# A change to a kernel

A Trainium2 kernel in raw Bass. Each change is traced through the code before it is run; then its result is given, and at the end why.

## The inputs

From the reference program:

~~~python
D_MODEL = 1024
BATCH = 1
SEQ = 512
DEPTH = 1
D_MIX = D_MODEL
HEAD_DIM = 64
N_Q_HEADS = 8
N_KV_HEADS = 2
Q_PER_KV = N_Q_HEADS // N_KV_HEADS
D_ATTN = N_Q_HEADS * HEAD_DIM
D_CONV = D_MIX - D_ATTN
CONV_WIDTH = 31
WINDOW = 128
BLOCK = 128
N_BUCKETS = 32
MAX_EXACT = N_BUCKETS // 2
MAX_DISTANCE = 128
D_FF = int(math.ceil(8 * D_MODEL / 3 / 256) * 256)
EPS = 1e-6
D_Q = N_Q_HEADS * HEAD_DIM
D_KV = N_KV_HEADS * HEAD_DIM
D_IN = D_Q + 2 * D_KV + 2 * D_CONV
A_GROUPS = 4
A_GROUP_DIM = 128
A_WIDTH = A_GROUPS * A_GROUP_DIM
CHUNK = 128
N_HEADS = 4
HEAD_DIM_2 = 128
B_WIDTH = N_HEADS * HEAD_DIM_2
KV_LATENT = 256
ROT_DIM = HEAD_DIM_2 // 4
IDX_HEADS = 4
IDX_DIM = 64
IDX_ROT = IDX_DIM // 4
TOPK_MAX = 256
Q_BLOCK = 128
ROPE_THETA = 500000.0
N_BRANCHES = 2
PEER_HEADS = 8
PEER_KEY_DIM = 256
PEER_HALF = PEER_KEY_DIM // 2
N_KEYS = 128
N_EXPERTS = N_KEYS * N_KEYS
PEER_TOPK = 16
PEER_BLOCK = 128
IN_WIDTH = sum(SPLITS)
_drawn_inputs = setup_inputs
def setup_inputs(seed=0):
    out = dict(first_inputs(seed))
    for name, value in second_inputs(seed + 1).items():
        if name != "x":
            out[name + "_2"] = value
    return out
def setup_inputs(seed=0):
    import zlib
    import numpy as np
    out = dict(_drawn_inputs(seed))
    spreads = {}
    factors = {'conv_ln_b': 3.159,
     'attn_sinks': 7.174,
     'norm1_g_2': 5.615,
     'v_norm_g_2': 25.198,
     'v_norm_b_2': 24.584,
     'spatial_b_2': 2.785,
     'kv_norm_g_2': 8.0,
     'q_norm_g_2': 8.0,
     'k_norm_g_2': 8.0,
     'norm2_g_2': 56.396}
    for name, (base, spread) in spreads.items():
        noise = np.random.default_rng([zlib.crc32(name.encode()), seed]).standard_normal(out[name].shape)
        drawn = base * np.exp(spread * noise) if base else spread * noise
        out[name] = __import__('jax').numpy.asarray(drawn.astype(out[name].dtype))
    for name, factor in factors.items():
        out[name] = (out[name] * factor).astype(out[name].dtype)
    return out
~~~

## The kernel

This version passes the check below. Parts that the changes do not touch are left out, as marked.

~~~python
import math
from contextlib import ExitStack
import numpy as np
import concourse.bass as bass
from concourse import mybir
F32 = mybir.dt.float32
F32R = mybir.dt.float32r
I32 = mybir.dt.int32
U32 = mybir.dt.uint32
ALU = mybir.AluOpType
ACT = mybir.ActivationFunctionType
AX_X = mybir.AxisListType.X
P = 128
T = 512
# ... lines 15 to 44 left out
TOK4 = 4
NFOUR = TD // TOK4
TSCAT = P
FIRST_FOUR = TSCAT // TOK4
# ... lines 49 to 75 left out
RING = 2
def fours_of(x):
    b = x - FIRST_GATE_UP
    if not 0 <= b < GATE_UPS:
        return range(0)
    fours = NFOUR - FIRST_FOUR
    return range(FIRST_FOUR + b * fours // GATE_UPS, FIRST_FOUR + (b + 1) * fours // GATE_UPS)
def rows_until(slot):
    ups = NEXP - FIRST_GATE_UP
    after = min(slot, GATE_UPS) + max(min(slot, ups) - GATE_UPS, 0)
# ... lines 86 to 106 left out
def block_pair_kernel(nc, A, onehot_rows, inv_freq, out):
    ctx = ExitStack()
    with ctx:
        def sb(name, shape, dt=F32, scope=ctx):
            return scope.enter_context(nc.sbuf_tensor(name, shape, dt))
        sems = {}
        def s(name):
            if name not in sems:
                sems[name] = ctx.enter_context(nc.semaphore(name))
            return sems[name]
        banks = [ctx.enter_context(nc.psum_tensor(f"bank{b}", [P, 512], F32)) for b in range(8)]
        number = {}
        def bank_of(key):
            return banks[number[key] % 8]
        def wait_full(eng, key):
            n = number[key]
            eng.wait_ge(s(f"full{n % 8}"), n // 8 + 1)
            return banks[n % 8]
        def wait_read(eng, key):
            n = number[key]
            eng.wait_ge(s(f"free{n % 8}"), n // 8 + 1)
        def frees(key):
            return s(f"free{number[key] % 8}")
        units = []
        unit_at = {}
        def unit(key, k, n, parts):
            unit_at[key] = len(units)
            units.append((k, n, parts))
# ... lines 135 to 222 left out
        xn = sb("xn", [P, RING, T])
# ... lines 224 to 234 left out
        vec_col, at = {}, 0
# ... lines 236 to 257 left out
        tap_diag = [tile[:, a, m * P:(m + 1) * P] for tile in (xn, cln) for a in range(2) for m in range(4)]
# ... lines 259 to 296 left out
        gvb = pflat[:, 0:1024].rearrange("p (a n) -> p a n", a=2)
        wsr = pflat[:, 1024:1536].rearrange("p (g n) -> p g n", g=GR)
        bsb = pflat[:, 1536:2048].rearrange("p (g n) -> p g n", g=GR)
        yflat = y[:, :, :].rearrange("p a b -> p (a b)")
        qk = yflat[:, 0:NT * 5 * P].rearrange("p (t h d) -> p t h d", t=NT, h=5)
        qi = yflat[:, NT * 5 * P:NT * 5 * P + NT * 6 * HD].rearrange("p (t h d) -> p t h d", t=NT, h=6)
        xnflat = xn[:, :, :].rearrange("p a n -> p (a n)")
        isc = [causal[:, :], isc1[:, :], xnflat[:, 0:3 * P], xnflat[:, 3 * P:7 * P]]
        kwT = rl[0:68, 1, :]
        yN = y[:, :, :].rearrange("p (t a) n -> p t (a n)", t=NT)
        junk = sq[:, :, :].rearrange("p a n -> p (a n)")
        half_sum, row_sum, half_mean, y_root, y_rec, h_sum, h_root, h_rec = (rst[:, i, :] for i in range(8))
        HALF = T // 2
        def half_of_tokens(half):
            return slice(half * HALF, half * HALF + HALF)
        def tiles_of(half):
            return (2 * half, 2 * half + 1)
        vflat = vga[:, :, :].rearrange("p a n -> p (a n)")
        att = [vflat[:, at:at + 4 * (b + 1) * P].rearrange("p (h n) -> p h n", h=4)
               for b, at in enumerate((0, 4 * P, 0, 0))]
        cnT = sq
        def rt_angle(f):
            return rt[:, f * P:f * P + NT * NROT]
        css, kss, vsum, vss = st2[:, 0:4], st2[:, 4:24], st2[:, 24:28], st2[:, 28:32]
        crs, krs, vrs, nmean = st2[:, 32:36], st2[:, 36:56], st2[:, 56:60], st2[:, 60:64]
        amax, ansum, arec = ([st2[:, at + 16 * b:at + 4 + 16 * b] for b in range(2)] for at in (64, 68, 72))
        vmean = st2[:, 76:80]
        late = ctx.enter_context(ExitStack())
        ac = sb("ac", [P, NAC, TD], F32, late)
        gidx = sb("gidx", [P, HS], U32, late)
        ggate = sb("ggate", [P, HS], F32, late)
        gdot = sb("gdot", [P, HS], F32, late)
        x_nat = sb("x_nat", [P, D], F32, late)
        with ExitStack() as sc:
            skn = sb("skn", [P, 2 * PH, P], F32, sc)
            skT = sb("skT", [P, 2 * PH, P], F32, sc)
            qq = sb("qq", [P, 2, T], F32, sc)
            subs = sb("subs", [P, 4, NT, P], F32, sc)
            wk = sb("wk", [P, NT, 2 * P], F32, sc)
            cand = sb("cand", [P, NT, NSUM], F32, sc)
            stop = sb("stop", [P, NT, 2 * PH, SEL], F32, sc)
            itop = sb("itop", [P, NT, 2 * PH, SEL], U32, sc)
            itf = sb("itf", [P, PH, 2 * NT, SEL], F32, sc)
            best = sb("best", [P, NT, PH, SEL], F32, sc)
            bpos = sb("bpos", [P, NT, PH, SEL], U32, sc)
            bits = sb("bits", [P, 2, 5, NT * SEL], U32, sc)
            bitf = sb("bitf", [P, 2, 5, NT * SEL], F32, sc)
            bdif = sb("bdif", [P, 2, 2, NT * SEL], F32, sc)
            bhf = sb("bhf", [P, PH, 2, NT, SEL], F32, sc)
            hot = sb("hot", [P, 2, 2 * NT, SEL, SEL], F32, sc)
            sel = sb("sel", [P, 3, NT, HS], F32, sc)
            bsum = sb("bsum", [P, NT * PH], F32, sc)
        ijcol, ghigh = sq, rt
        iota16 = iota128[:, 0:SEL]
        gd = nc.dram_tensor("gate_matrices", (NEXP, P, TSTAY), F32).ap()
        ad = nc.dram_tensor("activations", (NEXP, P, TD), F32).ap()
        with ExitStack() as sc:
            sb("below_kept", [P, 2, NEXP, GTOK], F32, sc)
            kept = sb("kept", [P, NKEPT, TD], F32, sc)
            ar = sb("ar", [P, NAG, TD], F32, sc)
            gr = sb("gr", [P, NAG, TSTAY], F32, sc)
        with ExitStack() as sc:
            Gs = sb("Gs", [P, 2, NEXP, GTOK], F32, sc)
            hots = sb("hots", [P, NQ, 2, TOK4, P], F32R, sc)
# ... lines 361 to 366 stand in the diff
        LOW_BY_DVE = unit_at[("u", FIRST_GATE_UP)]
        NORM_LOWS = [unit_at[key] + j for key in (("wg", 0), ("ci", 0), ("wq", 0)) for j in (1, 2)]
        BESIDE_TAPS = [u for u in range(unit_at[("ca", CC - 1)] + 1)
                       if u not in (unit_at[("q", 1)], unit_at[("q", 3)], unit_at[("cg", 3)], unit_at[("ca", 3)])]
        TAPS_PER_UNIT = 5
        def wait_low(eng, u):
            if u in BESIDE_TAPS:
                eng.wait_ge(s("w_beside"), BESIDE_TAPS.index(u) + 1)
            elif u in NORM_LOWS:
                eng.wait_ge(s("w_norm"), NORM_LOWS.index(u) + 1)
            elif u < LOW_BY_DVE:
                eng.wait_ge(s("w_lo"), sum(n not in BESIDE_TAPS and n not in NORM_LOWS for n in range(u + 1)))
            else:
                eng.wait_ge(s("w_low"), u - LOW_BY_DVE + 1)
        block = ctx.enter_context(nc.Block())
        @block.tensor
        def _(pe):
            taken = [0]
            def take(*key):
                n = taken[0]
                taken[0] += 1
                number[key] = n
                if n >= 8:
                    pe.wait_ge(s(f"free{n % 8}"), n // 8)
                return banks[n % 8]
            def full(last, *key):
                last.then_inc(s(f"full{number[key] % 8}"), 1)
            def split(out, wh, wl, xh, xl, first, last, begins=False):
                mm = pe.matmul(out, wh, xh, start=first, stop=False)
                if begins:
                    mm.then_inc(s("w_begun"), 1)
                pe.matmul(out, wh, xl, start=False, stop=False)
                return pe.matmul(out, wl, xh, start=False, stop=last)
            def unit_views(key):
                u = unit_at[key]
                k, n, _ = units[u]
                wait_low(pe, u)
                return [w[:, u % NW, 0:k * n].rearrange("p (k n) -> p k n", k=k) for w in (WH, WL)]
            def project(key, out, k0=0, col=0, cols=P, first=True, last=True, x0=0, ready=None, tokens=T, xh=XH, xl=XL,
                        between=None):
                wh, wl = unit_views(key)
                n = units[unit_at[key]][0]
                for k in range(n):
                    if ready:
                        pe.wait_ge(s(ready[0]), ready[1] + k + 1)
                    mm = split(out, wh[:, k, col:col + cols], wl[:, k, col:col + cols], xh[:, x0 + k, 0:tokens],
                               xl[:, x0 + k, 0:tokens],
                               first and k == 0, last and k == n - 1, begins=k == 0 and col == 0)
                    if between and k == between[0]:
                        between[1]()
                return mm
            def tile(unit_key, key, tokens=T, **kw):
                out = take(*key)
                full(project(unit_key, out[:, 0:tokens], tokens=tokens, **kw), *key)
            def square_sum():
                for k in range(CC):
                    pe.wait_ge(s("squares"), k + 1)
                    mm = pe.matmul(bank_of(("ss", 1))[:, :], ones[:, :], sq[:, k % RING, :], start=k == 0,
                                   stop=k == CC - 1)
                    if k < CC - 1:
                        mm.then_inc(s("squares_used"), 1)
                    else:
                        full(mm, "ss", 1)
            def turned(n, half):
                for t in tiles_of(half):
                    pe.wait_ge(s("rows_scaled"), (n - 1) * NT + t + 1)
                for pair in range(KD // 2):
                    out = take("xt", n, half, pair)
                    for j in range(2):
                        for i, t in enumerate(tiles_of(half)):
                            at, c = (2 * j + i) * P, 2 * pair + j
                            mm = pe.transpose(out[:, at:at + P], yN[:, t, c * P:(c + 1) * P], ident[:, :])
                    full(mm, "xt", n, half, pair)
# ... lines 440 to 764 left out
            def merge_unit(name, u, parts=(0, 1)):
# ... lines 766 to 768 left out
                for c in (2 * u + part for part in parts):
# ... lines 770 to 830 left out
            def up_and_gates():
                for x in range(2 * PH * UP_BY_PART, NEXP):
# ... lines 833 to 840 left out
                    for four in fours_of(x):
                        q = four % NQ
                        pe.wait_ge(s("hots_weighed"), four - FIRST_FOUR + 1)
                        for pair in range(2):
                            out = take("gm", four, pair)
                            for r in range(2):
                                both = weighted[:, q, 2 * pair + r, :, :].rearrange("p a n -> p (a n)")
                                mm = pe.matmul(out[:, 2 * r * P:2 * (r + 1) * P], hots[:, q, 1, 2 * pair + r, :], both,
                                               start=True, stop=True)
                            full(mm, "gm", four, pair)
# ... lines 851 to 892 left out
        def _(sp):
            def stream(u):
                k, n, parts = units[u]
                if u >= NR:
                    wait_low(sp, u - NR)
                for col, src in parts:
# ... lines 899 to 977 left out
            for u in range(unit_at[("u", 0)], unit_at[("u", NEXP - 1)] + 1):
# ... lines 979 to 982 left out
                for x in range(NEXP):
                    if unit_at[("u", x)] == u:
                        if NAC <= x < SENT + NAC:
                            store_activation(x - NAC)
                        if x == LOAD_AT:
                            for four in range(NFOUR - NQ, NFOUR):
                                wait_full(sp, ("gm", four, 1))
# ... lines 990 to 1000 left out
        def _(pool):
# ... lines 1002 to 1029 left out
            def scatter(k):
# ... lines 1031 to 1033 left out
                elif k % SEL == 0:
                    pool.wait_ge(s("scattered"), 16 * k)
                pool.indirect_dma_start(out=gate_cells[:, :],
                                        out_offset=bass.IndirectOffsetOnAxis(ap=scat_at[:, k:k + 1], axis=0),
                                        in_=scat_gate[:, k:k + 1], in_offset=None, compute_op=ALU.add).then_inc(
                                            s("scattered"), 16)
            pool.wait_ge(s("index_made"), 1)
            for row in range(2 * HS):
# ... lines 1042 to 1049 left out
                if scattered_until(row) == HS > scattered_until(row - 1):
                    pool.wait_ge(s("scattered"), 16 * HS)
                    for four in range(NFOUR - NQ, NFOUR):
                        wait_full(pool, ("gm", four, 1))
                    for tt in range(TSCAT // GTOK, NGT - NGSTAY):
                        pool.wait_ge(s(f"g_out{tt}"), 16)
# ... lines 1056 to 1058 left out
        def _(act):
            cast = [0]
            arrived = [0] * NR
            def cast_to(key_or_u, ahead=2):
                u1 = key_or_u if type(key_or_u) is int else unit_at[key_or_u] + ahead
                while cast[0] <= min(u1, len(units) - 1):
                    u = cast[0]
                    k, n, parts = units[u]
                    arrived[u % NR] += 16 * len(parts)
# ... lines 1068 to 1070 left out
                    act.activation(WH[:, u % NW, 0:k * n], wraw[:, u % NR, 0:k * n], ACT.Copy).then_inc(s("w_hi"), 1)
# ... lines 1072 to 1094 left out
            def norm_root(n, t):
# ... lines 1096 to 1098 left out
                elif n:
# ... lines 1100 to 1106 left out
            def high_half(n, half, gain, chunks=range(KD)):
                tok = half_of_tokens(half)
                for c in chunks:
                    src = wait_full(act, ("xt", n, half, c // 2))
                    at = c % 2 * HALF
                    act.activation(XH[:, c, tok], src[:, at:at + HALF], ACT.Copy, scale=vcol(gain, c)).then_inc(
                        s("x_hi"), 1)
            def prepare():
# ... lines 1115 to 1121 left out
                for c in range(KD):
                    act.wait_ge(s(f"xt_landed{c}"), 16)
                    act.activation(XH[:, c, :], y[:, c, :], ACT.Copy, scale=vcol("mix_pre", c)).then_inc(s("xt_hi"), 1)
# ... lines 1125 to 1131 left out
            def spread_roots():
                src = wait_full(act, ("spread",))
                act.activation(rstd[:, :], src[:, :], ACT.Copy).then_inc(frees(("spread",)), 1)
            def bias_rows():
                src = wait_full(act, ("brow",))
                act.activation(brow, src[0:NH, 0:SKEW], ACT.Copy).then_inc(frees(("brow",)), 1)
# ... lines 1138 to 1140 left out
            def first_projections():
# ... lines 1142 to 1149 left out
                for key, dst in [(("vT", 0), vT[:, :])] + [(("q", c), q1[:, c, :]) for c in range(4)]:
                    cast_to(("v", 0) if key == ("vT", 0) else key)
                    src = wait_full(act, key)
                    act.activation(dst, src[:, :], ACT.Copy).then_inc(frees(key), 1)
                    last_chunk_diags()
                    if key == ("q", 0):
                        src = wait_full(act, ("v", 0))
                        for t in range(NT):
                            last = act.activation(v1[:, t, :], src[:, t * P:(t + 1) * P], ACT.Copy,
# ... lines 1159 to 1164 left out
            def last_chunk_diags():
                for w in range(diags[0], diags[0] + next(stages, 0)):
# ... lines 1167 to 1170 left out
                    act.activation(tap_diag[w % len(tap_diag)], ident[:, :], ACT.Copy,
                                   scale=taps[:, at:at + 1]).then_inc(s("diags_made"), 1)
                    diags[0] = w + 1
            def attention():
# ... lines 1175 to 1187 left out
                for b in range(NT):
                    if b + 1 < NT:
                        exps(b + 1)
                    for i in range(NH // 2):
# ... lines 1192 to 1195 left out
                        act.activation(pT1[:, 2 * i:2 * i + 2, kt0:2, :],
                                       src[:, :].rearrange("p (h t q) -> p h t q", h=2, t=2)[:, :, kt0:2, :],
                                       ACT.Copy).then_inc(frees(("pT", b, i)), 1)
# ... lines 1199 to 1201 left out
                    act.activation(XH[:, 0:4, b * P:(b + 1) * P], src[:, :].rearrange("p (c q) -> p c q", c=4),
                                   ACT.Copy).then_inc(s("att_hi"), 1)
            def conv_tail():
# ... lines 1205 to 1210 left out
                for c in range(CC):
# ... lines 1212 to 1214 left out
                    act.activation(XH[:, 4 + c, :], cacc[:, c, :], ACT.Copy).then_inc(s("conv_hi"), 1)
                cast_to(("pw", 1), 1)
                for c in range(CC):
                    src = wait_full(act, ("pw", c))
                    act.activation(conv_out[:, 4 + c, :], src[:, :], ACT.Copy).then_inc(s("pw_hi"), 1)
            def rows_and_norm(name, j, last, gain):
# ... lines 1221 to 1256 left out
                if n == 3:
                    for q in range(4):
                        src = wait_full(act, ("sk", q))
                        act.activation(skT[:, 4 * q:4 * q + 4, :].rearrange("p a b -> p (a b)"), src[:, :],
                                       ACT.Copy).then_inc(frees(("sk", q)), 1)
# ... lines 1262 to 1264 left out
            def feed_forward():
                def high(c):
                    wait_read(act, ("fu", c))
                    act.activation(fH[:, c, :], ff[:, c % 2, :], ACT.Copy).then_inc(s("f_hi"), 1)
# ... lines 1269 to 1285 left out
            def second_projections():
# ... lines 1287 to 1291 left out
                for t in range(NT):
                    src = wait_full(act, ("ci", t))
                    act.activation(vga[:, t, 0:256], src[:, 0:256], ACT.Square, accum_out=css[:, t:t + 1])
                    act.activation(qi[:, t, 0:4, :], src[:, 256:512].rearrange("p (h d) -> p h d", h=4), ACT.Copy)
                    act.activation(ck[:, t, :], src[:, 0:256], ACT.Copy).then_inc(frees(("ci", t)), 1)
# ... lines 1297 to 1300 left out
                act.activation(kwT[:, :], src[0:68, :], ACT.Copy).then_inc(frees(("kw", 0)), 1)
# ... lines 1302 to 1316 left out
                act.activation(qi[:, :, 4, :], kw[:, :, 0:64], ACT.Copy)
                act.activation(widx[:, :, :], kw[:, :, 64:68], ACT.Copy, scale=0.5).then_inc(frees(("kwn", 0)), 1)
                u2(1)
                u2(2)
                for h in range(3):
                    src = wait_full(act, ("iT", h))
                    act.activation(qiT[:, h, :], src[:, :], ACT.Copy).then_inc(frees(("iT", h)), 1)
                for j in range(2):
                    src = wait_full(act, ("cT", j))
                    act.activation(cnT[:, j, :], src[:, :], ACT.Copy).then_inc(frees(("cT", j)), 1)
                u2(3)
                index_relu(1)
                for i in range(2):
                    src = wait_full(act, ("kv", i))
                    kv = src[:, :].rearrange("p (t j n) -> p t j n", t=2, j=2)
                    act.activation(qk[:, 2 * i:2 * i + 2, 4, :], kv[:, :, 0, :], ACT.Copy)
                    act.activation(vv[:, 2 * i:2 * i + 2, :], kv[:, :, 1, :], ACT.Copy).then_inc(frees(("kv", i)), 1)
# ... lines 1334 to 1337 left out
                for t in range(NT):
                    src = wait_full(act, ("qn", t))
                    act.activation(qk[:, t, 0:4, :], src[:, :].rearrange("p (h d) -> p h d", h=4), ACT.Copy).then_inc(
                        frees(("qn", t)), 1)
                src = wait_full(act, ("wT", 0))
                act.activation(wT[:, :, :], src[:, :].rearrange("p (g n) -> p g n", g=GR), ACT.Copy).then_inc(
# ... lines 1344 to 1361 left out
            def sparse_attention():
                def heads():
                    for h in range(5):
                        src = wait_full(act, ("hT", h))
                        act.activation(qkT[:, h, :], src[:, :], ACT.Copy).then_inc(frees(("hT", h)), 1)
# ... lines 1367 to 1379 left out
                def branch_a():
# ... lines 1381 to 1383 left out
                    for c in range(4):
                        act.activation(aH[:, c, :], ug[:, c, :], ACT.Copy).then_inc(s("branch_a_hi"), 1)
                def probs(b):
                    for kt in range(b + 1):
# ... lines 1388 to 1390 left out
                        act.activation(pT2[:, kt, :, :].rearrange("p h q -> p (h q)"), src[:, :], ACT.Copy).then_inc(
                            frees(("pT2", b, kt)), 1)
                def values(b):
                    src = wait_full(act, ("yb", b))
                    act.activation(bH[:, :, b * P:(b + 1) * P], src[:, :].rearrange("p (h q) -> p h q", h=4),
                                   ACT.Copy).then_inc(s("branch_b_hi"), 1)
# ... lines 1397 to 1422 left out
            def merge_and_out():
                def high(c):
                    act.wait_ge(s("merged"), c + 1)
                    act.activation(XH[:, c, :], gt[:, c, :], ACT.Copy).then_inc(s("merged_hi"), 1)
                cast_to(("wb", 0), 2)
                high(0)
                cast_to(("wb", 1), 2)
                high(1)
                high(2)
                cast_to(("wa", 2), 2)
                high(3)
                cast_to(("wb", 2), 2)
                high(4)
                cast_to(("wa", 3), 2)
                high(5)
                cast_to(("wb", 3), 2)
                high(6)
                high(7)
            def ranked_by(hp):
                return hp // 2 * 3 + hp % 2 + 1
            def choose_experts():
                def sub(hp):
                    src = wait_full(act, ("sub", hp))
                    if hp >= 4:
                        act.wait_ge(s("ranked"), ranked_by(hp - 4))
                    act.activation(subs[:, hp % 4, :, :].rearrange("p a b -> p (a b)"), src[:, :], ACT.Copy).then_inc(
                        frees(("sub", hp)), 1)
                for hp in range(2 * PH):
                    cast_to(("wq", hp), 2)
                    for p in (0, 1) if hp == 0 else () if hp == 1 else (hp,):
                        src = wait_full(act, ("q2", p))
                        if p >= 2:
                            wait_full(act, ("sub", p - 2))
                        act.activation(qq[:, p % 2, :], src[:, :], ACT.Copy).then_inc(frees(("q2", p)), 1)
                    for x in range(hp * UP_BY_PART, (hp + 1) * UP_BY_PART):
                        activate(x)
                    for p in (0, 1) if hp == 0 else () if hp == 1 else (hp,):
                        sub(p)
            def activate(x):
                cast_to(("u", x), 2)
                src = wait_full(act, ("a", x))
                if NAC <= x < SENT:
                    act.wait_ge(s(f"a_out{x % NAC}"), 16 * (x // NAC))
                act.activation(ac[:, x % NAC, :] if x < SENT else kept[:, x - SENT, :], src[:, 0:TD], ACT.Gelu_apprx_tanh).then_inc(
                    frees(("a", x)), 1)
            def up_and_gates():
                for x in range(2 * PH * UP_BY_PART, NEXP):
                    if x == FIRST_GATE_UP - UP_AFTER_SEL:
                        for t in range(TSCAT // P, NTD):
                            src = wait_full(act, ("sel", t))
                            tok = slice(t * P, (t + 1) * P)
                            act.activation(ijcol[:, 0, tok], src[:, 0:P], ACT.Copy)
                            act.activation(ijcol[:, 1, tok], src[:, P:2 * P], ACT.Copy)
                            act.activation(ghigh[:, tok].bitcast(F32R), src[:, 2 * P:3 * P], ACT.Copy).then_inc(
                                s("gates_high"), 1)
                    activate(x)
                    if x == NEXP - 2:
                        for n in range(2):
                            high_weighed(n)
                    if x == EXPS_AFTER:
                        act.wait_ge(s("best_less_max"), 1)
                        flat = best[:, :, :, :].rearrange("p a b c -> p (a b c)")
# ... lines 1485 to 1490 stand in the diff
            def weigh_hots(four):
                act.wait_ge(s("hots_made"), four - FIRST_FOUR + 1)
                for r in range(TOK4):
                    tok, t = four * TOK4 + r, four * TOK4 // P
                    for part, gate in enumerate((ghigh[:, tok:tok + 1], ijcol[:, t - 1, tok - t * P:tok - t * P + 1])):
# ... lines 1496 to 1501 stand in the diff
                if at + TOK4 == GTOK and tt < NGT - NGSTAY:
                    for n in range(tt * per, (tt + 1) * per):
                        for pair in range(2):
                            wait_read(act, ("gm", n, pair))
                    act.dma_start(gd.rearrange("i j t -> j i t")[:, :, tt * GTOK:(tt + 1) * GTOK], Gs[:, tt % 2, :, :]).then_inc(s(f"g_out{tt}"), 16)
            def activate_rows(slot):
                for n, (first, end) in enumerate(((0, UP_ROWS_1), (UP_ROWS_1, UP_ROWS_2))):
                    if slot == slot_after_row(end - 1) + 2:
                        act.wait_ge(s("rows_used"), end)
                        act.activation(gdot[:, first:end], gdot[:, first:end], ACT.Gelu_apprx_tanh).then_inc(
                            s("rows_active"), 1)
            def high_weighed(x):
                act.wait_ge(s("ga"), x + 1)
                if x >= NGA:
                    act.wait_ge(s("down_done"), x - NGA + 1)
                act.activation(GH[:, x % NGA, :], ga[:, x % 2, :], ACT.Copy).then_inc(s("ga_hi"), 1)
            def down():
                for x in range(NEXP):
                    cast_to(("e", x), 2)
                    if x + 2 < NEXP:
                        high_weighed(x + 2)
                    activate_rows(NEXP - FIRST_GATE_UP + x)
            prepare()
            first_projections()
            attention()
            conv_tail()
            rows_and_norm("wo", 0, 3, "ffn_pre")
            feed_forward()
            rows_and_norm("wd", 1, KF // 2 - 1, "norm1")
            second_projections()
            sparse_attention()
            merge_and_out()
            rows_and_norm("wo2", 2, 3, "norm2")
            choose_experts()
            up_and_gates()
            down()
        @block.vector
        def _(dve):
            links = [0]
            def link(ins):
                links[0] += 1
                ins.then_inc(s("dve_link"), 1)
                dve.wait_ge(s("dve_link"), links[0])
            def step(ins):
                ins.then_inc(s("dve_link"), 1)
                links[0] += 1
                return links[0]
            def inverse_root(m):
                wait_read(dve, ("ss", m))
                link(dve.reciprocal(rstd[:, :], rt[:, :]))
            def scale_rows(n, t):
                dve.wait_ge(s("norm_roots"), n * NT + t + 1)
                link(dve.reciprocal(h_rec[:, t:t + 1], h_root[:, t:t + 1]))
                dve.tensor_scalar(yN[:, t, :], hN[:, t, :], h_rec[:, t:t + 1], None, ALU.mult).then_inc(s("rows_scaled"), 1)
            def low_half(n, half, gain, chunks=range(KD)):
                tok = half_of_tokens(half)
                for c in chunks:
                    dve.wait_ge(s("x_hi"), (2 * (n - 1) + half) * KD + c // 2 * 2 + 2)
                    src = wait_full(dve, ("xt", n, half, c // 2))
                    at = c % 2 * HALF
                    made = dve.scalar_tensor_tensor(out=XL[:, c, tok], in0=src[:, at:at + HALF], scalar=vcol(gain, c),
                                                    in1=XH[:, c, tok].bitcast(F32), op0=ALU.mult, op1=ALU.subtract)
# ... lines 1564 to 1571 left out
            def add_rows(j, t):
# ... lines 1573 to 1576 left out
                dve.scalar_tensor_tensor(out=hN[:, t, :], in0=yN[:, t, :], scalar=y_rec[:, t:t + 1], in1=hN[:, t, :],
                                         op0=ALU.mult, op1=ALU.add).then_inc(s("rows_added"), 1)
            def rows_and_norm(j, gain):
                n = j + 1
                if j < 2:
# ... lines 1582 to 1584 left out
                    dve.tensor_scalar(half_mean, half_sum, 1.0 / D, EPS, ALU.mult, ALU.add).then_inc(s("half_means"), 1)
# ... lines 1586 to 1618 left out
            def add_directly(h, t):
                src = wait_full(dve, ("rows", 2, h, t))
                at = hN[:, t, h * 512:h * 512 + 512]
                dve.tensor_tensor(at, at, src[:, :], ALU.add).then_inc(frees(("rows", 2, h, t)), 1)
# ... lines 1623 to 1660 left out
            def tap(c, w):
                odd = c == 2 and w % 2
                acc, lane = (y[:, 0, :], "odd") if odd else (cacc[:, c, :], c)
                if w == 0:
# ... lines 1665 to 1667 left out
                    before[lane] = step(dve.tensor_scalar(acc, hpad[:, c, 0:T], taps[:, c:c + 1], vcol("dw_b", c),
                                                          ALU.mult, ALU.add))
# ... lines 1670 to 1675 left out
                done = dve.scalar_tensor_tensor(out=acc, in0=hpad[:, c, w:w + T], scalar=scale, in1=acc, op0=ALU.mult,
                                                op1=ALU.add)
                if w == TAPS - 1 and c == 2:
                    dve.wait_ge(s("dve_link"), step(done))
                    dve.tensor_tensor(acc, acc, y[:, 0, :], ALU.add).then_inc(s("conv_done"), 1)
                elif w == TAPS - 1:
# ... lines 1682 to 1684 left out
            def convolution():
# ... lines 1686 to 1692 left out
                def some(n):
                    for c, w in [pair for _, pair in zip(range(n), left)]:
# ... lines 1695 to 1716 left out
            def attention(some):
                dve.wait_ge(s("bias_landed"), 16)
                dve.wait_ge(s("sinks_landed"), 16)
                def logits(b):
# ... lines 1721 to 1723 left out
                    for i in range(NH // per):
# ... lines 1725 to 1728 left out
                        dve.scalar_tensor_tensor(out=sc1[:, b % 2, heads, 0:w],
                                                 in0=src[:, :].rearrange("p (j w) -> p j w", w=w),
                                                 scalar=rq[:, b:b + 1], in1=biasT[:, heads, 2 * P - w:2 * P],
                                                 op0=ALU.mult, op1=ALU.add).then_inc(frees(("sc", b, i)), 1)
                    wait_read(dve, ("sc", b, NH // per - 1))
                    link(dve.tensor_reduce(st[:, 0, :], sc1[:, b % 2, :, 0:w], AX_X, ALU.max))
# ... lines 1735 to 1737 left out
                def normalise(b):
# ... lines 1739 to 1741 left out
                    link(dve.tensor_tensor(st[:, 5, :], st[:, 2, :], st[:, 4, :], ALU.add))
# ... lines 1743 to 1752 left out
                def last_chunk(g):
                    src = wait_full(dve, ("cv", g))
                    at = cacc[:, CC - 1, :]
                    if g == 0:
                        done = dve.tensor_scalar(at, src[:, :], vcol("dw_b", CC - 1), None, ALU.add)
                    else:
                        wait_read(dve, ("cv", g - 1))
                        done = dve.tensor_tensor(at, at, src[:, :], ALU.add)
# ... lines 1761 to 1821 left out
            def angles():
# ... lines 1823 to 1829 left out
                for f in range(2):
                    quarter = 0.25 if f == 0 else 0.0
                    r = rt_angle(f)
                    link(dve.tensor_scalar(turns, ang, 1.0 / (2 * math.pi), quarter, ALU.mult, ALU.add))
                    link(dve.tensor_scalar(turns, turns, ROUND, -ROUND, ALU.add, ALU.add))
                    link(dve.scalar_tensor_tensor(out=r, in0=turns, scalar=-TURN[0], in1=ang, op0=ALU.mult, op1=ALU.add))
                    for part in TURN[1:]:
                        link(dve.scalar_tensor_tensor(out=r, in0=turns, scalar=-part, in1=r, op0=ALU.mult, op1=ALU.add))
                    link(dve.tensor_scalar(r, r, quarter * 2 * math.pi, PI_BELOW, ALU.add, ALU.min))
                    dve.tensor_scalar(r, r, -PI_BELOW, None, ALU.max).then_inc(s("angles"), 1)
            def rotate(x, half, at, heads, signal=None):
# ... lines 1841 to 1849 left out
                last = dve.tensor_tensor(x2, tmp[2], tmp[3], ALU.add)
# ... lines 1851 to 1863 left out
            def index_sums(b):
                n = (b + 1) * P
                sc = isc[b]
                for h in range(4):
                    wait_read(dve, ("ix", b, h))
                    w = widx[:, b, h:h + 1]
                    if h == 0:
                        add = dve.tensor_scalar(sc, rl[:, 0, 0:n], w, None, ALU.mult)
                    else:
                        dve.wait_ge(s("index_added"), 4 * (b - 1) + h)
                        add = dve.scalar_tensor_tensor(out=sc, in0=rl[:, h % 2, 0:n], scalar=w, in1=sc,
                                                       op0=ALU.mult, op1=ALU.add)
                    add.then_inc(s("index_added"), 1)
                dve.wait_ge(s("index_added"), 4 * b)
                dve.wait_ge(s("causal_made"), 2)
                link(dve.tensor_tensor(sc[:, b * P:n], sc[:, b * P:n], causal[:, :], ALU.add))
# ... lines 1880 to 1886 left out
            def head_norms():
# ... lines 1888 to 1891 left out
                for t in range(NT):
# ... lines 1893 to 1895 left out
                    last = dve.tensor_reduce(kss[:, 5 * t:5 * t + 5], sqs, AX_X, ALU.add)
# ... lines 1897 to 1911 left out
            def value_norms():
                dve.wait_ge(s("v_root"), 1)
                link(dve.reciprocal(vrs, vrs))
                for t in range(NT):
# ... lines 1916 to 1918 left out
                    dve.tensor_tensor(v, v, gvb[:, 1, :], ALU.add).then_inc(s("v_normed"), 1)
            def spatial_gating():
                for t in range(NT):
# ... lines 1922 to 1924 left out
                    dve.tensor_tensor(z, src[:, :].rearrange("p (g n) -> p g n", g=GR), bsb[:, :, :], ALU.add).then_inc(
# ... lines 1926 to 1928 left out
            def sparse_logits(b):
# ... lines 1930 to 1938 left out
                for h in range(4):
                    src = wait_full(dve, ("at", b, h))
                    dve.scalar_tensor_tensor(out=att[b][:, h, :], in0=src[:, 0:n], scalar=P ** -0.5,
                                             in1=isc[b], op0=ALU.mult, op1=ALU.add).then_inc(
# ... lines 1943 to 1945 left out
                link(dve.tensor_reduce(amax[b % 2], att[b], AX_X, ALU.max))
# ... lines 1947 to 1991 left out
            def merge_and_out():
# ... lines 1993 to 2006 left out
                for c in range(KD):
# ... lines 2008 to 2012 left out
                    dve.tensor_tensor(gt[:, c, :], gt[:, c, :], gt[:, KD + c, :], ALU.add).then_inc(s("merged"), 1)
# ... lines 2014 to 2036 left out
            def choose_experts():
# ... lines 2038 to 2044 left out
                def best_of_sums(h):
                    n, a, b = WIDE * SEL, stop[:, :, 2 * h, :], stop[:, :, 2 * h + 1, 0:NARROW]
                    dve.tensor_tensor(cand[:, :, 0:n].rearrange("p t (a b) -> p t a b", a=WIDE),
                                      a[:, :, 0:WIDE].unsqueeze(3).to_broadcast([P, NT, WIDE, SEL]),
                                      stop[:, :, 2 * h + 1, :].unsqueeze(2).to_broadcast([P, NT, WIDE, SEL]), ALU.add)
                    made = [step(dve.tensor_tensor(
                        cand[:, :, n:NSUM].rearrange("p t (a b) -> p t a b", a=SEL - WIDE),
                        a[:, :, WIDE:SEL].unsqueeze(3).to_broadcast([P, NT, SEL - WIDE, NARROW]),
                        b.unsqueeze(2).to_broadcast([P, NT, SEL - WIDE, NARROW]), ALU.add))] * NT
# ... lines 2054 to 2071 left out
                def rank_difference(h):
                    dve.wait_ge(s("dve_link"), split_at[h])
                    at = bitf[:, h % 2]
                    dve.scalar_tensor_tensor(out=bdif[:, h % 2, 0, :], in0=at[:, 2, :],
                                             scalar=float(WIDE - WIDE * SEL // NARROW), in1=at[:, 0, :],
                                             op0=ALU.add, op1=ALU.subtract)
                    split_at[h] = step(dve.tensor_tensor(bdif[:, h % 2, 1, :], at[:, 3, :], at[:, 1, :], ALU.subtract))
                def ranks(h):
# ... lines 2080 to 2082 left out
                    dve.tensor_tensor(bhf[:, h, :, :, :].rearrange("p a t s -> p a (t s)"), at[:, 0:2, :], dif,
                                      ALU.add).then_inc(s("ranks"), 1)
# ... lines 2085 to 2100 left out
                def sum_picked(h):
                    dve.wait_ge(s("picked"), h + 1)
                    dve.tensor_reduce(sel[:, 0:2, :, h * SEL:(h + 1) * SEL].rearrange("p a t s -> p (a t) s"),
                                      hot[:, h % 2, :, :, :], AX_X, ALU.add).then_inc(s("summed"), 1)
                def row_state():
                    dve.wait_ge(s("gain_row_landed"), 16)
                    dve.scalar_tensor_tensor(out=x_nat[:, :], in0=hN[:, NTD, :], scalar=h_rec[:, NTD:NT], in1=gain_row,
                                             op0=ALU.mult, op1=ALU.mult).then_inc(s("x_nat_made"), 1)
# ... lines 2109 to 2140 left out
                dve.wait_ge(s("gate_exps"), 1)
                link(dve.tensor_reduce(bsum[:, :], b3, AX_X, ALU.add))
                link(dve.reciprocal(bsum[:, :], bsum[:, :]))
                link(dve.tensor_tensor(sel[:, 2, :, :].rearrange("p t (h s) -> p (t h) s", h=PH), b3,
                                       bsum[:, :].unsqueeze(2).to_broadcast([P, NT * PH, SEL]), ALU.mult))
                sum_picked(PH - 1)
                dve.wait_ge(s("summed"), PH)
                dve.scalar_tensor_tensor(out=gidx[:, :], in0=sel[:, 0, NTD, :], scalar=float(N_KEYS),
                                         in1=sel[:, 1, NTD, :], op0=ALU.mult, op1=ALU.add).then_inc(
                                             s("index_made"), 1)
                dve.tensor_copy(ggate[:, :], sel[:, 2, NTD, :]).then_inc(s("gates_copied"), 1)
                expert = step(dve.scalar_tensor_tensor(out=scat_expert[:, :], in0=sel[:, 0, 0, :], scalar=float(N_KEYS),
                                                       in1=sel[:, 1, 0, :], op0=ALU.mult, op1=ALU.add))
                dve.tensor_copy(scat_gate[:, :], sel[:, 2, 0, :])
                dve.wait_ge(s("own_row_made"), 1)
                dve.wait_ge(s("dve_link"), expert)
                dve.scalar_tensor_tensor(out=scat_at[:, :], in0=scat_expert[:, :], scalar=float(TSTAY),
                                         in1=own_row[:, 0:1].to_broadcast([P, HS]), op0=ALU.mult, op1=ALU.add).then_inc(
                                             s("scatter_made"), 1)
            def low(u, made=s("w_low")):
                if u >= len(units):
                    return
                k, n, _ = units[u]
                dve.wait_ge(s("w_hi"), u + 1)
                if u >= NW:
                    dve.wait_ge(s("w_begun"), u - NW + 2)
                dve.tensor_tensor(WL[:, u % NW, 0:k * n], wraw[:, u % NR, 0:k * n],
                                  WH[:, u % NW, 0:k * n].bitcast(F32), ALU.subtract).then_inc(made, 1)
            def use_row(row):
                dve.wait_ge(s(f"row_landed{row % NGATHER}"), 16 * (row // NGATHER + 1))
                at = gathered[:, row % NGATHER, :]
                if row == 0:
                    dve.wait_ge(s("x_nat_made"), 1)
                if row == HS:
                    dve.wait_ge(s("gates_copied"), 1)
                if row < HS:
                    dve.tensor_tensor_reduce(out=at, in0=at, in1=x_nat[:, :], scale=1.0, scalar=0.0, op0=ALU.mult, op1=ALU.add,
                                             accum_out=gdot[:, row:row + 1]).then_inc(s("rows_used"), 1)
                    return
                for n, (first, end) in enumerate(((0, UP_ROWS_1), (UP_ROWS_1, UP_ROWS_2))):
                    if row - HS == first:
                        dve.wait_ge(s("rows_active"), n + 1)
                        link(dve.tensor_tensor(gdot[:, first:end], gdot[:, first:end], ggate[:, first:end], ALU.mult))
                dve.wait_ge(s("rows_used"), row)
                dve.scalar_tensor_tensor(out=hN[:, NTD, :], in0=at, scalar=gdot[:, row - HS:row - HS + 1],
                                         in1=hN[:, NTD, :], op0=ALU.mult, op1=ALU.add).then_inc(s("rows_used"), 1)
            def use_rows(slot):
                for row in range(rows_until(slot), rows_until(slot + 1)):
                    use_row(row)
            def gate_matrices():
                def hots_of(x):
                    for four in fours_of(x):
                        if four >= FIRST_FOUR + NQ:
                            wait_full(dve, ("gm", four - NQ, 1))
                        q, tok = four % NQ, slice(four * TOK4, (four + 1) * TOK4)
                        dve.tensor_tensor(hots[:, q, :, :, :],
                                          iota128[:, :].unsqueeze(1).unsqueeze(1).to_broadcast([P, 2, TOK4, P]),
                                          ijcol[:, :, tok].unsqueeze(3).to_broadcast([P, 2, TOK4, P]),
                                          ALU.is_equal).then_inc(s("hots_made"), 1)
                def add_gates(four):
                    per = GTOK // TOK4
                    tt, at = four // per, four % per * TOK4
# ... lines 2203 to 2211 stand in the diff
                    dve.tensor_tensor(ijcol[:, t - 1, 0:P], bank_of(("sel", t))[:, 2 * P:3 * P],
                                      ghigh[:, t * P:(t + 1) * P], ALU.subtract).then_inc(frees(("sel", t)), 1)
                for t in range(TSCAT // P, NTD):
                    wait_read(dve, ("sel", t))
                hots_of(FIRST_GATE_UP)
                low(LOW_BY_DVE + 1)
                for row in range(EARLY):
                    use_row(row)
                for x in range(FIRST_GATE_UP, NEXP):
                    hots_of(x + 1)
                    if x == NEXP - 2:
                        for n in range(2):
                            weigh(n)
                    low(unit_at[("u", x)] + 2)
                    for four in fours_of(x - 1):
                        add_gates(four)
                    if x == NEXP - 1:
                        low_weighed(0)
                    use_rows(x - FIRST_GATE_UP)
            def weigh(x):
                dve.wait_ge(s(f"ag_landed{x % NAG}"), sum(32 if NAG <= n < SENT else 16 for n in range(x % NAG, x + 1, NAG)))
                if x < NAG:
                    dve.wait_ge(s("first_gates_landed"), 16 * NAG)
                if x >= 2:
                    dve.wait_ge(s("ga_lo"), x - 1)
                if x >= SENT:
                    wait_read(dve, ("a", x))
                if x == 0:
                    for four in range(TSTAY // TOK4, NFOUR):
                        for pair in range(2):
                            wait_read(dve, ("gm", four, pair))
                a = ar[:, x % NAG, :] if x < SENT else kept[:, x - SENT, :]
                dve.tensor_tensor(ga[:, x % 2, 0:TSTAY], a[:, 0:TSTAY], gr[:, x % NAG, :], ALU.mult)
                dve.tensor_tensor(ga[:, x % 2, TSTAY:TD].rearrange("p (a t) -> p a t", a=NGSTAY),
                                  a[:, TSTAY:TD].rearrange("p (a t) -> p a t", a=NGSTAY), Gs[:, :, x, :],
                                  ALU.mult).then_inc(s("ga"), 1)
            def low_weighed(x):
                dve.wait_ge(s("ga_hi"), x + 1)
                dve.tensor_tensor(GL[:, x % NGA, :], ga[:, x % 2, :], GH[:, x % NGA, :].bitcast(F32),
                                  ALU.subtract).then_inc(s("ga_lo"), 1)
            def down():
                for x in range(NEXP):
                    if x + 2 < NEXP:
                        weigh(x + 2)
                    if x + 1 < NEXP:
                        low_weighed(x + 1)
                    use_rows(NEXP - FIRST_GATE_UP + x)
                    low(unit_at[("e", x)] + 2)
                for i in range(2 * NTD):
                    src = wait_full(dve, ("y2", i // 2, i % 2))
                    cols = slice(i % 2 * 512, i % 2 * 512 + 512)
                    dve.tensor_tensor(o_sb[:, i // 2, cols], src[:, :], hN[:, i // 2, cols], ALU.add).then_inc(
                        frees(("y2", i // 2, i % 2)), 1)
            prepare()
            attention(convolution())
            conv_tail()
            rows_and_norm(0, "ffn_pre")
            feed_forward()
            rows_and_norm(1, "norm1")
            second_projections()
            sparse_attention()
            merge_and_out()
# ... lines 2274 to 2329 left out
~~~

## The check

Each version is built for the chip and then run in the instruction-level simulator with its race detector on. The run must end, and the outputs must be finite and agree with the reference within bounds. A version can fail by a data race, a semaphore race, a deadlock, NaN or inf, wrong values, a read of memory that it has not written, or a refusal by the build. The simulator fills memory that was never written with NaN and refuses most reads of bytes that still belong to an earlier tile. The race detector takes semaphore waits and drains, with what follows from them, as order. Queue order serves between TensorE's matmuls and transposes, except in the row-tile case below; on another engine it does not order a compute instruction's write after an earlier compute instruction's read, whatever the distance. It also counts as data races, when nothing orders them, two engines on one PSUM bank and 32-partition quadrant, reads included; two matmuls from different row tiles of one tiling mode into one bank and quadrant; and two Pool instructions in which different Q7 cores both read or both write the same 16 partitions, the cores being counted from each operand's start partition. A wait on an engine's compute instruction covers its earlier compute instructions. Most reads of SBUF or PSUM bytes last written under another tensor's name are refused, padding included.

## Change 1, to the kernel above

~~~diff
--- before.py
+++ after.py
@@ -361,6 +361,7 @@
             weighted = sb("weighted", [P, NQ, TOK4, 2, P], F32R, sc)
         gathered = y[:, :, :].rearrange("p (r a) n -> p r (a n)", r=NGATHER)
         gain_row = xn[:, :, :].rearrange("p a n -> p (a n)")
+        high_part = xn[:, :, :].rearrange("p a n -> p (a n)")[:, 0:2 * TOK4 * P].rearrange("p (f t i) -> p f t i", f=2, t=TOK4)
         gate_cells = gd.rearrange("x p (t a) -> (x p t) a", a=1)
         u_rows = A["peer_u_rows"]
         v_rows = A["peer_v_2"].rearrange("x p a d -> (x p) (a d)")
@@ -1485,6 +1486,8 @@
                         act.activation(flat, flat, ACT.Exp).then_inc(s("gate_exps"), 1)
                     for four in fours_of(x + 1):
                         weigh_hots(four)
+                    for four in fours_of(x):
+                        copy_high(four)
                     for four in fours_of(x - 1):
                         store_gates(four)
                     activate_rows(x - FIRST_GATE_UP)
@@ -1496,6 +1499,15 @@
                         made = act.activation(weighted[:, four % NQ, r, part, :], hots[:, four % NQ, 0, r, :].bitcast(F32),
                                               ACT.Copy, scale=gate)
                 made.then_inc(s("hots_weighed"), 1)
+            def copy_high(four):
+                for pair in range(2):
+                    if four >= FIRST_FOUR + 2:
+                        wait_read(act, ("gm", four - 2, pair))
+                    elif pair == 0:
+                        act.wait_ge(s("x_nat_made"), 1)
+                    parts = wait_full(act, ("gm", four, pair))[:, :].rearrange("p (t a i) -> p t a i", t=2, a=2)
+                    act.activation(high_part[:, four % 2, 2 * pair:2 * pair + 2, :], parts[:, :, 0, :], ACT.Copy).then_inc(
+                        s("high_copied"), 1)
             def store_gates(four):
                 per = GTOK // TOK4
                 tt, at = four // per, four % per * TOK4
@@ -2203,9 +2215,11 @@
                     if at == 0 and tt >= TSCAT // GTOK + 2:
                         dve.wait_ge(s(f"g_out{tt - 2}"), 16)
                     for pair in range(2):
-                        parts = wait_full(dve, ("gm", four, pair))[:, :].rearrange("p (t a i) -> p i t a", t=2, a=2)
-                        dve.tensor_reduce(Gs[:, tt % 2, :, at + 2 * pair:at + 2 * pair + 2], parts, AX_X,
-                                          ALU.add).then_inc(frees(("gm", four, pair)), 1)
+                        dve.wait_ge(s("high_copied"), 2 * (four - FIRST_FOUR) + pair + 1)
+                        parts = bank_of(("gm", four, pair))[:, :].rearrange("p (t a i) -> p i t a", t=2, a=2)
+                        dve.tensor_tensor(Gs[:, tt % 2, :, at + 2 * pair:at + 2 * pair + 2],
+                                          high_part[:, four % 2, 2 * pair:2 * pair + 2, :].rearrange("p t i -> p i t"),
+                                          parts[:, :, :, 1], ALU.add).then_inc(frees(("gm", four, pair)), 1)
                 low(LOW_BY_DVE)
                 for t in range(TSCAT // P, NTD):
                     dve.wait_ge(s("gates_high"), t - TSCAT // P + 1)
~~~

### Trace

1. The diff, in order.
 - Allocation area: `high_part` is a new view of `xn`, flat columns 0 to 2*TOK4*P, shaped [P, 2, 4, 128].
 - ACT loop in `up_and_gates`: `copy_high(four)` for `fours_of(x)` goes between `weigh_hots` of x+1 and `store_gates` of x-1.
 - ACT: `copy_high` is new. It waits on `free` or `x_nat_made`, then on `full`, copies the a=0 half of a "gm" bank to `high_part`, and increments `high_copied`.
 - DVE `add_gates`: the wait on `full` becomes a wait on `high_copied`, and the reduce over a becomes a `tensor_tensor` of `high_part` and the a=1 half. The increment of `frees(("gm", four, pair))` stays.

2. Size of the view. `xn` is `[P, RING, T]` with RING 2 and T 512, so 1024 floats per partition. The view takes 2*4*128 = 1024, which fills it exactly, and `xn` is F32 by the default of `sb`. No SBUF is added. `xn` sits in `ctx`, which is never closed early, so no tensor allocated after it takes its bytes. This closes.

3. Shapes and values. The bank is written by PE as `out[:, 2 * r * P:2 * (r + 1) * P]`, each token holding `weighted[..., part, :]` for two parts. For pair 1 the columns are 0:256 (token 2) and 256:512 (token 3). The view `"p (t a i) -> p t a i"` gives t=2, a=2, i=128; `parts[:, :, 0, :]` is [P, 2, 128], matching `high_part[:, four % 2, 2:4, :]`. On DVE, `parts[:, :, :, 1]` from `"p i t a"` is [P, 128, 2], the rearranged `high_part` is [P, 128, 2], and the `Gs` slice is [P, NEXP, 2] with the same order. The old reduce summed a=0 and a=1; the new add sums the same two numbers. The ScalarE Copy is fp32 to fp32. Values agree.

4. Legality. The Trainium skill's PSUM page says a VectorE instruction may take at most one tensor input from PSUM, the second being read as zeros. Here in0 is SBUF (`high_part`) and in1 is PSUM, so the limit holds. ScalarE may read PSUM and write SBUF. All operands start at partition 0.

5. Is the bank ever in use by two engines? For four 32, pair 0: PE finishes and raises `full`; ACT waits on it and copies; `high_copied` becomes 1; DVE waits for `2 * 0 + 0 + 1 = 1`. Pair 1 gives 2. A middle four, 50, pair 1: ACT has made 2*18 + 2 = 38 copies, and DVE waits for 38. If the last four is 95, pair 1, both are 128. ACT is the only incrementer and copies in the same order, so each value names one copy. DVE dropped its own `full` wait, but the copy followed that wait, so the PE write is ordered through ACT. PE's next `take` waits on `free`, raised by the DVE add, which is after the ACT read. The three engines take the bank in turn, and each use still raises `free` once.

6. Is `high_part` overwritten while DVE reads it? Slots alternate as `four % 2`. Four 34, pair 0, writes the half last read for four 32, pair 0, and ACT first does `wait_read(act, ("gm", four - 2, pair))`. That semaphore is raised by the very add that read the half. This also orders ACT's write after its own earlier write. Fours 32 and 33 touch untouched slots and take the other branch.

7. Does the first write collide with the older contents of `xn`? The last printed use is `gain_row`: DVE waits `gain_row_landed` at 16, reads it in `row_state`, and that instruction raises `x_nat_made`. Both early fours wait for it at pair 0, and pair 1 follows on ACT's queue. So the DMA write and the DVE read are both before. The earlier uses (`isc`, `tap_diag`) precede the DMA that loaded the row. DVE reads `high_part` only after `high_copied`, so every byte read is freshly written under `xn`. The lines where `row_state` is called are left out; the function stands in `choose_experts`, and `use_row(0)` already needs its signal.

8. Can the new waits close a cycle? At ACT's trip x the order is `activate(x)` (with `cast_to` reaching two units ahead), `weigh_hots` of x+1, `copy_high` of x, `store_gates` of x-1. First trip: fours of FIRST_GATE_UP were weighed at trip FIRST_GATE_UP-1, so PE can fill their banks, and ACT needs only PE and `x_nat_made`.
 Middle trip: `copy_high` of x waits for the add of four-2. DVE's trip x does `hots_of(x + 1)`, then `low(unit_at[("u", x)] + 2)`, whose high half ACT cast in `activate(x)`, then adds fours of x-1, whose copies ACT made in trip x-1. If a trip holds at most one four, four-2 lies in x-1 or earlier, and the wait is met by DVE's trip x.

9. What if a trip holds three fours? Then the third copy would need the add of the first, which DVE makes in trip x+1 after `low` waits on a cast that ACT makes in `activate(x + 1)`. That would be a cycle. The count is 64 fours if TD is 384 (NTD 3), spread over GATE_UPS trips, so 32 trips or more avoid that cycle. The line that sets GATE_UPS is left out. The number stays open; no printed line shows more than one per trip, so no failure follows from it.

10. Bank supply at two fours per trip: five banks each trip. The last "gm" banks of x reuse those of x-2, of `a` x-1 and of the first "gm" pair of x-1. At one four per trip the supply is looser.

11. `store_gates` now comes after `copy_high` on ACT. DVE's add at a new `tt` waits for `g_out{tt - 2}`. That group's last four precedes the awaited one by a whole group of GTOK/TOK4 fours plus one, so with a group of several fours ACT issued its store in an earlier trip. At the tail, `weigh(0)` already waits for all adds of stayed gates; on DVE these precede it exactly as before, and their copies lie one ACT trip earlier than those adds.

12. Weighing. The riskiest access is ACT's write of `high_part` over a slot DVE may be reading; `wait_read(act, ("gm", four - 2, pair))` closes it, with `x_nat_made` closing the first use. The one thing unresolved is the hidden count of fours per trip, which could only make a deadlock. On the printed lines the forecast is a pass.

Verdict before the run: it passes the check (chance of passing: 77 in 100).

### Result

The version passed the check. It also gave the right result on a Trainium2 chip.

## Why change 1 passed

A near version failed with a data race:

~~~text
RaceCondition: Single-core race (core 0)
WRITE(gr) without proper synchronization with prior op READ(high_part) which is DVE instruction #1701, but this WRITE is only synchronized with DVE instructions through #1694. The current op is SDMA packets on SWDGE queue 0 (qPoolDynamic) engines 0,1,2,3,4,5,6,7,8,9,10,11,12,13,14,15 (#218 on engine 0).
Prior Instruction I-22404 : DVE TensorTensor wait:S[high_copied]>=125 out=[dt.float32@Gs_set+8248:[[16384, 128], [64, 128], [1, 2]]] in=[dt.float32@high_part_set:[[512, 128], [1, 128], [128, 2]], dt.float32@bank6_set+128:[[512, 128], [1, 128], [256, 2]]] op=AluOpType.add  update:S[free6]++1
[cut]
~~~

From that version to this one:

~~~diff
--- before.py
+++ after.py
@@ -360,7 +360,7 @@
             hots = sb("hots", [P, NQ, 2, TOK4, P], F32R, sc)
             weighted = sb("weighted", [P, NQ, TOK4, 2, P], F32R, sc)
-            high_part = sb("high_part", [P, TOK4, P], F32, sc)
         gathered = y[:, :, :].rearrange("p (r a) n -> p r (a n)", r=NGATHER)
         gain_row = xn[:, :, :].rearrange("p a n -> p (a n)")
+        high_part = xn[:, :, :].rearrange("p a n -> p (a n)")[:, 0:2 * TOK4 * P].rearrange("p (f t i) -> p f t i", f=2, t=TOK4)
         gate_cells = gd.rearrange("x p (t a) -> (x p t) a", a=1)
         u_rows = A["peer_u_rows"]
@@ -1502,8 +1502,10 @@
             def copy_high(four):
                 for pair in range(2):
-                    if four > FIRST_FOUR:
-                        wait_read(act, ("gm", four - 1, pair))
+                    if four >= FIRST_FOUR + 2:
+                        wait_read(act, ("gm", four - 2, pair))
+                    elif pair == 0:
+                        act.wait_ge(s("x_nat_made"), 1)
                     parts = wait_full(act, ("gm", four, pair))[:, :].rearrange("p (t a i) -> p t a i", t=2, a=2)
-                    act.activation(high_part[:, 2 * pair:2 * pair + 2, :], parts[:, :, 0, :], ACT.Copy).then_inc(
+                    act.activation(high_part[:, four % 2, 2 * pair:2 * pair + 2, :], parts[:, :, 0, :], ACT.Copy).then_inc(
                         s("high_copied"), 1)
             def store_gates(four):
@@ -2217,5 +2219,5 @@
                         parts = bank_of(("gm", four, pair))[:, :].rearrange("p (t a i) -> p i t a", t=2, a=2)
                         dve.tensor_tensor(Gs[:, tt % 2, :, at + 2 * pair:at + 2 * pair + 2],
-                                          high_part[:, 2 * pair:2 * pair + 2, :].rearrange("p t i -> p i t"),
+                                          high_part[:, four % 2, 2 * pair:2 * pair + 2, :].rearrange("p t i -> p i t"),
                                           parts[:, :, :, 1], ALU.add).then_inc(frees(("gm", four, pair)), 1)
                 low(LOW_BY_DVE)
~~~

The place most likely to break is where `high_part` lives. Here it is a view of `xn`, made by `sb("xn", [P, RING, T])` in the outer `ctx`. Its 2*4*128 = 1024 floats fill `xn` and share no bytes with `gr`.

The near version made it with `sb("high_part", [P, TOK4, P], F32, sc)`, in the last scope with `Gs`, `hots` and `weighted`. The scope before it, already closed, holds `kept`, `ar` and `gr`, so the two reuse space. The message names the pair: a Pool-queue DMA writes `gr` over `high_part` while DVE #1701 (`high_copied>=125`, so four 94, pair 0) reads it, with DVE ordered only through #1694.

The printed Pool waits, `wait_full(pool, ("gm", four, 1))`, follow the matmuls. They cover `hots` and `weighted`, which PE reads, but the DVE add comes after PE has finished. The printed `g_out{tt}` waits cover only the groups that are stored, and four 94 is in one that stays. That these waits guard the `gr` load is likely; the load itself is left out.

Reusing `xn` brings its own hazard with `gain_row`, closed by `act.wait_ge(s("x_nat_made"), 1)`, which the reading DVE instruction raises. From four 34 on, `wait_read(act, ("gm", four - 2, pair))` protects each half.

The deciding rule, from the message, is that a write needs a semaphore path from every earlier reader of those bytes on another engine.

The trace in hindsight. The forecast was right. Step 2 decided it: `xn` "sits in `ctx`, which is never closed early", so no later tensor takes its bytes. Steps 6 and 7 closed the reuse inside `xn`. Step 9 left the fours per trip open because the line that sets `GATE_UPS` is left out. The pass shows that the feared cycle does not arise. Step 10 traced two fours per trip and only remarked that one is looser. Step 7's claim that the earlier uses of `xn` precede the row's DMA, and step 11's group size, also rested on left-out lines. The message's `Gs` step, 16384 = 2*128*64, gives 64 tokens per group, or 16 fours, as step 11 needed. The trace did not name `gr`, whose load raced with the `high_part` that the near version placed in the last scope."}

To carry over. When a change adds a scratch buffer, check which other scope reuses its bytes, and whether the waits before that tensor's load cover the engine that reads the new buffer; waits on the matmuls do not cover a later VectorE read.
